# A change to a kernel

A Trainium2 kernel in raw Bass. Each change is traced through the code before it is run; then its result is given, and at the end why.

## The inputs

From the reference program:

~~~python
D_MODEL = 2048
BATCH = 1
SEQ = 256
DEPTH = 1
DEC_BATCH = 8
DEC_SEQ = 4
PAST_LEN = 2048
PAGE_SIZE = 128
N_META = 16
D_CONV = D_MODEL
CONV_W = 3
GLA_HEADS = 4
GLA_DK = D_MODEL // 2 // GLA_HEADS
GLA_DV = D_MODEL // GLA_HEADS
GLA_HK = GLA_HEADS * GLA_DK
GLA_HV = GLA_HEADS * GLA_DV
GATE_RANK = 16
GATE_NORM = 16.0
CHUNK = 64
D_FF = 4 * D_MODEL
ALPHA = (2 * DEPTH) ** 0.25
BETA = (8 * DEPTH) ** -0.25
EPS = 1e-5
SPLITS = (D_CONV, D_CONV, D_CONV, GLA_HK, GLA_HK, GLA_HV, GLA_HV, GATE_RANK, D_MODEL, D_MODEL)
D_IN_PROJ = D_CONV * 3 + GLA_HK * 2 + GLA_HV * 2 + GATE_RANK + D_MODEL * 2
kernel_name = 'gated_conv_gla_hybrid_step'
_drawn_inputs = setup_inputs
def setup_inputs(seed: int = 0) -> dict:
    key = jax.random.key(seed)
    ks = jax.random.split(key, 20)
    f32 = jnp.float32
    n = lambda k, shape, s: jax.random.normal(k, shape, f32) * s
    return {
        'x_prompt': n(ks[0], (BATCH, SEQ, D_MODEL), 1.0),
        'x_sample': n(ks[1], (DEC_BATCH, DEC_SEQ, D_MODEL), 1.0),
        'state_conv': n(ks[2], (DEPTH, DEC_BATCH, CONV_W - 1, D_CONV), 1.0),
        'state_gla': n(ks[3], (DEPTH, DEC_BATCH, GLA_HEADS, GLA_DK, GLA_DV), 1.0),
        'meta': n(ks[4], (N_META, D_MODEL), 1.0),
        'ln_in_w': 1.0 + n(ks[5], (D_MODEL,), 0.02),
        'ln_in_b': n(ks[6], (D_MODEL,), 0.02),
        'w_in': n(ks[7], (DEPTH, D_MODEL, D_IN_PROJ), D_MODEL ** -0.5),
        'conv_w': n(ks[8], (DEPTH, CONV_W, D_CONV), CONV_W ** -0.5),
        'w_a2': n(ks[9], (DEPTH, GATE_RANK, GLA_HK), GATE_RANK ** -0.5),
        'b_a2': n(ks[10], (DEPTH, GLA_HK), 0.1),
        'gn_w': 1.0 + n(ks[11], (DEPTH, GLA_DV), 0.02),
        'w_o': n(ks[12], (DEPTH, D_MODEL, D_MODEL), BETA * D_MODEL ** -0.5),
        'ln1_w': 1.0 + n(ks[13], (DEPTH, D_MODEL), 0.02),
        'ln1_b': n(ks[14], (DEPTH, D_MODEL), 0.02),
        'w1': n(ks[15], (DEPTH, D_MODEL, D_FF), D_MODEL ** -0.5),
        'w2': n(ks[16], (DEPTH, D_FF, D_MODEL), BETA * D_FF ** -0.5),
        'ln2_w': 1.0 + n(ks[17], (DEPTH, D_MODEL), 0.02),
        'ln2_b': n(ks[18], (DEPTH, D_MODEL), 0.02),
    }
def setup_inputs(seed=0):
    import zlib
    import numpy as np
    out = dict(_drawn_inputs(seed))
    spreads = {}
    factors = {'gn_w': 8.0, 'ln1_b': 2.674, 'ln2_w': 2.819, 'ln2_b': 2.841}
    for name, (base, spread) in spreads.items():
        noise = np.random.default_rng([zlib.crc32(name.encode()), seed]).standard_normal(out[name].shape)
        drawn = base * np.exp(spread * noise) if base else spread * noise
        out[name] = __import__('jax').numpy.asarray(drawn.astype(out[name].dtype))
    for name, factor in factors.items():
        out[name] = (out[name] * factor).astype(out[name].dtype)
    return out
~~~

## The kernel

This version passes the check below. Parts that the changes do not touch are left out, as marked.

~~~python
from contextlib import ExitStack
import concourse.bass as bass
from concourse import mybir
F32 = mybir.dt.float32
F32R = mybir.dt.float32r
BF16 = mybir.dt.bfloat16
ALU = mybir.AluOpType
ACT = mybir.ActivationFunctionType
AX_X = mybir.AxisListType.X
P = 128
D = 2048
KT = D // P
META, SEQ = 16, 256
NSEQ, DSEQ = 8, 4
DEC = NSEQ * DSEQ
PROMPT = META + SEQ
T = PROMPT + DEC
N = T - META
HEADS, DK, DV = 4, 256, 512
DT = DK // P
RANK = 16
FF = 4 * D
# ... lines 23 to 26 left out
NB = GW // P
UK = 2
UNITS = KT // UK
SLOTS = 4
HG = 8
# ... lines 32 to 34 left out
TT = 96
NTT = N // TT
FB = FF // D
# ... lines 38 to 40 left out
P_INW, P_INB, P_LW, P_LB, P_BA, P_GN, P_CW = 0, 16, 32, 48, 64, 72, 76
P_ALL = P_CW + CW * KT
LEVELS = [1, 2, 4, 8, 16, 32, 64]
USES = [
# ... lines 45 to 49 left out
BEFORE = [7, 6, 5, 1]
# ... lines 51 to 61 left out
QW = Q_LO + 48
def build(nc, x_prompt, x_sample, state_conv, state_gla, meta, ln_in_w, ln_in_b, w_in, conv_w,
# ... lines 64 to 66 left out
    with ExitStack() as ctx:
        scope = [ctx]
        def sb(name, shape, dt=F32):
            return scope[-1].enter_context(nc.sbuf_tensor(name, shape, dt))
        def sem(name):
            return ctx.enter_context(nc.semaphore(name))
# ... lines 73 to 75 left out
        x_hi = sb("x_hi", [P, KT, T], F32R)
        x_lo = sb("x_lo", [P, KT, T], F32R)
        mix = sb("mix", [P, KT, N])
        ident = sb("ident", [P, P])
        ones = sb("ones", [P, P])
        params = sb("params", [P, P_ALL])
# ... lines 82 to 88 left out
        stage = sb("stage", [P, NB, N])
# ... lines 90 to 99 left out
        def phase(alloc):
            with ExitStack() as inner:
                scope.append(inner)
                got = alloc()
                scope.pop()
            return got
# ... lines 106 to 120 left out
                S=sb("S", [P, DT, DV]), S0=sb("S0", [P, S0_SLOTS, DT, DV]), uD=sb("uD", [P, NB, NSEQ, 6]),
                tails=sb("tails", [P, NB, 18]), ebl=sb("ebl", [P, DT, 11]),
                ss=sb("ss", [P, 3]), rs=sb("rs", [P, 3]), ms=sb("ms", [P, 3]))
        hb = phase(head_buffers)
        lev, eb, kh, bT, qh, prod, ktok, kst, vst = (hb[k] for k in "lev eb kh bT qh prod ktok kst vst".split())
        V, Fs, kt2, kstk, kms, tmpA, wa2h, onT, QK = (hb[k] for k in "V F kt2 kstk kms tmpA wa2h onT QK".split())
        A, B, vtok, vstk, att, S, S0, uD = (hb[k] for k in "A B vtok vstk att S S0 uD".split())
# ... lines 128 to 130 left out
        def state_parts():
            return sb("s_hi", [P, 2, DT, DV], F32R), sb("s_lo", [P, 2, DT, DV], F32R)
        def o2_parts():
            return sb("o2_low", [48, DV]), sb("o2_sum", [48, DV])
        def tail_buffers():
# ... lines 136 to 147 stand in the diff
        gbank = [ctx.enter_context(nc.psum_tensor(f"gbank{n}", [P, 512], F32)) for n in range(4)]
        raw_landed = [sem(f"raw_landed{s}") for s in range(SLOTS)]
        k_landed = [sem(f"k_landed{s}") for s in range(SLOTS)]
        hi_ready = sem("hi_ready")
        lo_ready = sem("lo_ready")
        units_used = sem("units_used")
        bank_full = sem("bank_full")
        bank_free = [sem(f"bank_free{n}") for n in range(NB)]
        g_full = [sem(f"g_full{n}") for n in range(4)]
        g_free = [sem(f"g_free{n}") for n in range(4)]
# ... lines 158 to 178 left out
        dve_step = sem("dve_step")
# ... lines 180 to 215 left out
        m_ready = sem("m_ready")
        tail_stored = sem("tail_stored")
        fhi_ready = sem("fhi_ready")
        f_ready = sem("f_ready")
        x_staged = sem("x_staged")
# ... lines 221 to 226 stand in the diff
        acc_ready = sem("acc_ready")
        sq2_ready = sem("sq2_ready")
        row_scaled = sem("row_scaled")
        rows_seen = sem("rows_seen")
        ln_split = sem("ln_split")
# ... lines 232 to 240 left out
        def banks_full(g, n):
            return NB * g + n + 1
        def bank_frees(g):
            return g + 2
# ... lines 245 to 254 left out
        G_END = [BEFORE[k] + len(USES[k]) * HEADS for k in range(4)]
        WO_G, FF_G = HG * HEADS, HG * HEADS + NB
        LAST_B = FB - 1
        def w1_group(b, j):
            return FF_G + 2 * NB * b + j
# ... lines 260 to 262 left out
        def alone(engine):
            engine.sem_inc(waits_alone, 1)
        PIECES = [(t, slice(q * GW, (q + 1) * GW)) for q in range(D // GW) for t in range(NTT)]
        shift_bank = [*bank, *gbank[0:3]]
        def split_hi(act, g, i, with_k=None):
            s = i % SLOTS
            act.wait_ge(raw_landed[s], landed(g, i))
            if with_k is not None:
                act.wait_ge(k_landed[s], 16 * (2 * with_k + 1 + i // SLOTS))
            if i >= SLOTS:
                act.wait_ge(units_used, (UNITS - 1) * g + i - SLOTS + 1)
            elif not (isinstance(g, int) and g == 0):
                if i < SLOTS - 1:
                    act.wait_ge(units_used, (UNITS - 1) * (g - 1) + i + SLOTS + 1)
                else:
                    act.wait_ge(bank_full, banks_full(g - 1, NB - 1))
            nc.scalar.activation(w_hi[:, s, :, :], raw[:, s, :, :], ACT.Copy).then_inc(hi_ready, 1)
        def split_lo(dve, g, i):
            s = i % SLOTS
            dve.wait_ge(hi_ready, UNITS * g + i + 1)
            nc.vector.tensor_tensor(w_lo[:, s, :, :], raw[:, s, :, :], w_hi[:, s, :, :].bitcast(F32),
                                    ALU.subtract).then_inc(lo_ready, 1)
        def dense_group(pe, g, a_hi, a_lo, cols, operand=None, between=None, after=None, second=None):
            for i in range(UNITS):
                s = i % SLOTS
                pe.wait_ge(lo_ready, SLOTS + UNITS * g + i + 1)
                if operand is not None:
                    pe.wait_ge(*operand(i))
                for n in range(NB):
                    if i == 0:
                        pe.wait_ge(bank_free[n], bank_frees(g - 1))
                    c0, c1 = cols[n]
                    out = bank[n][:, 0:c1 - c0]
                    for kk in range(UK):
                        kt = UK * i + kk
                        if kt == 1 and n == 0 and second is not None:
                            pe.wait_ge(*second)
                        wh, wl = w_hi[:, s, kk, n * P:(n + 1) * P], w_lo[:, s, kk, n * P:(n + 1) * P]
                        nc.tensor.matmul(out, wh, a_hi[:, kt, c0:c1], start=(kt == 0), stop=False)
                        nc.tensor.matmul(out, wh, a_lo[:, kt, c0:c1], start=False, stop=False)
                        last = nc.tensor.matmul(out, wl, a_hi[:, kt, c0:c1], start=False, stop=(kt == KT - 1))
                    if i == UNITS - 1:
                        last.then_inc(bank_full, 1)
                if i < UNITS - 1:
                    last.then_inc(units_used, 1)
                if i == SLOTS - 1 and between is not None:
# ... lines 309 to 324 stand in the diff
        def transpose(out, in_, rows):
            return nc.tensor.transpose(out, in_, ident[0:rows, 0:rows])
        def row_transposes(pe, first, g, free=None):
            for n in range(NB):
                pe.wait_ge(bank_free[n], bank_frees(g))
                for t in range(NTT):
                    if n == 0:
                        pe.wait_ge(*((g_free[t], first(t)) if free is None else free(t)))
                    last = transpose(gbank[t][0:TT, n * P:(n + 1) * P], stage[:, n, t * TT:(t + 1) * TT], P)
# ... lines 334 to 337 left out
        def _(sp):
            sp.dma_start(xrow[0:META, 2, :], x_prompt[0, 2 * P - META:SEQ, :]).then_inc(x_landed[2], 16)
            sp.dma_start(xrow[META:META + DEC, 2, :], x_sample.rearrange("a b d -> (a b) d")).then_inc(x_landed[2], 16)
            sp.dma_start(xrow[0:META, 0, :], meta).then_inc(x_landed[0], 16)
            sp.dma_start(xrow[META:P, 0, 0:D // 2], x_prompt[0, 0:P - META, 0:D // 2]).then_inc(x_landed[0], 16)
            sp.dma_start(xrow[META:P, 0, D // 2:D], x_prompt[0, 0:P - META, D // 2:D]).then_inc(x_half_landed[0], 16)
            sp.dma_start(xrow[:, 1, 0:D // 2], x_prompt[0, P - META:2 * P - META, 0:D // 2]).then_inc(x_landed[1], 16)
            sp.dma_start(xrow[:, 1, D // 2:D], x_prompt[0, P - META:2 * P - META, D // 2:D]).then_inc(x_half_landed[1], 16)
            for src, at, rows in [(ln_in_w, P_INW, 16), (ln_in_b, P_INB, 16), (ln1_w[0], P_LW, 16), (ln1_b[0], P_LB, 16),
                                  (b_a2[0], P_BA, 8), (gn_w[0], P_GN, 4)]:
                sp.dma_start(prow[at:at + rows, :], src.rearrange("(r c) -> r c", c=P)).then_inc(prow_landed, 16)
            sp.dma_start(prow[P_CW:P_ALL, :], conv_w[0].rearrange("w (r c) -> (w r) c", c=P)).then_inc(prow_landed, 16)
            sp.dma_start(wa1[:, :, :], w_in[:, WA:WA + P].rearrange("(k p) c -> p k c", p=P)).then_inc(wa1_landed, 16)
            def load_unit(u, slot, src):
                sp.wait_ge(lo_ready, u + 1)
                alone(sp)
                sp.dma_start(raw[:, slot, :, :], src.rearrange("(k p) c -> p k c", p=P))\
                    .then_inc(raw_landed[slot], 16)
            def load_group(g, w, row0, col):
                for i in range(UNITS):
                    load_unit(UNITS * g + i, i % SLOTS, w[bass.ds(row0 + i * UK * P, UK * P), bass.ds(col, GW)])
            for h in range(HEADS):
                for j, first in enumerate([CC, None, WV, CX, CB, WGA, WG, WGB]):
                    if first is not None:
                        load_group(HG * h + j, w_in, 0, first + h * GW)
                        continue
                    for i in range(UNITS):
                        s, rows = i % SLOTS, slice(i * UK * P, (i + 1) * UK * P)
                        sp.wait_ge(lo_ready, UNITS * (HG * h + j) + i + 1)
                        sp.dma_start(raw[:, s, :, 0:DK], w_in[rows, bass.ds(WQ + h * DK, DK)]
# ... lines 368 to 379 stand in the diff
                a, e = t * TT, (t + 1) * TT
                n_prompt = min(e, SEQ) - a
                sp.dma_start(y_prompt[0, a:a + n_prompt, c], yrow[0:n_prompt, t, c]).then_inc(out_stored, 16)
                if n_prompt < TT:
                    sp.dma_start(y_sample.rearrange("a b d -> (a b) d")[:, c],
                                 yrow[n_prompt:TT, t, c]).then_inc(out_stored, 16)
            sp.wait_ge(out_stored, 16 * (D // GW) * (NTT + 1))
            for s in range(S0_SLOTS):
                sp.wait_ge(s0_stored[s], 1 + 16 * HEADS * len(range(s, NSEQ, S0_SLOTS)))
            sp.wait_ge(S_stored, 1 + 16 * HEADS)
            sp.wait_ge(tail_stored, 1 + 32 * HEADS)
        @block.tensor
        def _(pe):
# ... lines 393 to 473 left out
            def sequences(h, j):
                if j not in PIECE_SEQS:
                    return None
                def after(unit):
# ... lines 478 to 499 left out
            for h in range(HEADS):
                for j in range(HG):
# ... lines 502 to 558 left out
                            last = nc.tensor.matmul(gbank[0][:, :], qh[:, d, :], S[:, d, :], start=False,
                                                    stop=(d == DT - 1))
                        last.then_inc(g_full[0], 1)
                        state_update(h, "s1", ktok[:, 1, :, :], vtok[:, 1, :])
                    if j == 7:
                        rows_to_features(h, 3, "o2T", (lambda n: gbank[3][:, n * 48:(n + 1) * 48],
# ... lines 565 to 589 stand in the diff
            used = [NB + 1, NB, NB]
            def row_bank_free(j):
# ... lines 592 to 598 stand in the diff
            pe.wait_ge(nb_parts_ready, 1)
            for t in range(NTT):
                last = transpose(gbank[3][0:5, t * TT:(t + 1) * TT], nb_parts[0:TT, t, :].bitcast(F32), TT)
            last.then_inc(nb_cols_full, 1)
            pe.wait_ge(nb_cols_ready, 1)
            pe.wait_ge(ln_parts_landed, 16 * 5)
            for m, (t, c) in enumerate(PIECES):
                k = m % len(shift_bank)
                if k == m and k < NB:
                    pe.wait_ge(bank_free[k], bank_frees(END_G))
                elif k == m:
                    pe.wait_ge(row_scaled, NTT * (NB - 1) + k - NB + 1)
# ... lines 611 to 615 left out
        def _(act):
# ... lines 617 to 627 left out
            def normalise_rows(i, rows, count):
                act.wait_ge(row_scale, count)
                nc.scalar.activation(xrow[0:rows, i, :], xrow[0:rows, i, :], ACT.Identity, bias=nbias[0:rows, i:i + 1],
                                     scale=rstd[0:rows, i:i + 1]).then_inc(row_done, 1)
            normalise_rows(0, P, 1)
            act.wait_ge(g_full[0], 1)
            nc.scalar.activation(params[:, :], gbank[0][:, 0:P_ALL], ACT.Copy).then_inc(g_free[0], 1)
            normalise_rows(2, T - 2 * P, 2)
            act.wait_ge(g_full[1], 1)
            nc.scalar.activation(stT[:, :, :], gbank[1][:, 0:16 * KT], ACT.Copy).then_inc(g_free[1], 1)
            act.wait_ge(wa1_landed, 16)
            act.wait_ge(const_ready, 1)
            nc.scalar.activation(wa1_parts[:, :, 0:RANK], wa1[:, :, 0:RANK], ACT.Copy).then_inc(wa1_split, 1)
            act.wait_ge(g_free[0], 1)
            for k in range(KT):
# ... lines 643 to 646 left out
                nc.scalar.activation(hf[:, k % HF_SLOTS, :], gbank[n][:, 0:T], ACT.Identity,
                                     bias=params[:, P_INB + k:P_INB + k + 1],
                                     scale=params[:, P_INW + k:P_INW + k + 1]).then_inc(g_free[n], 1)
# ... lines 650 to 655 left out
            def evacuate(g, dst, func, scale=1.0):
                for n in range(NB):
                    act.wait_ge(bank_full, banks_full(g, n))
                    nc.scalar.activation(dst(n), bank[n][:, 0:dst(n).shape[-1]], func,
                                         scale=(scale if n < DT else 1.0)).then_inc(bank_free[n], 1)
            def normalise(h, c, k, use, rows, summed=None):
                o = gbank[k] if summed is None else summed
                act.wait_ge(g_full[k], g_filled(h, k, use))
                nc.scalar.activation(junk[0:rows, :], o[0:rows, :], ACT.Square,
                                     accum_out=ss[0:rows, c:c + 1]).then_inc(ss_ready, 1)
                act.wait_ge(rs_ready, 3 * h + c + 1)
                if summed is None:
                    act.wait_ge(g_full[2], g_filled(h, 2, f"s{c}"))
                dst = vtok[0:rows, c, :] if summed is None else o2_low[:, :]
                nc.scalar.activation(dst, o[0:rows, :], ACT.Copy,
                                     scale=rs[0:rows, c:c + 1]).then_inc(g_free[k], 1)
# ... lines 672 to 695 left out
            def head(h, final=False):
                for j in range(HG):
                    g = HG * h + j
                    for i in range(SLOTS, UNITS):
# ... lines 700 to 708 left out
                        if j == 3 and i < 7:
                            lv = i - SLOTS
                            act.wait_ge(dist_ready, 7 * h + 4 + lv + 1)
                            nc.scalar.activation(lev[:, lv, :, 0:2 * CHUNK], lev[:, lv, :, 0:2 * CHUNK], ACT.Exp,
                                                 scale=1.0 / 16).then_inc(exp_ready, 1)
# ... lines 714 to 762 left out
                    if j == 0:
                        for d in range(DT):
                            act.wait_ge(g_full[d], g_filled(h, d, f"z{d}"))
                            nc.scalar.activation(lev[:, 2, d, :], gbank[d][:, 0:T], ACT.Identity,
                                                 bias=params[:, bass.ds(P_BA + DT * h + d, 1)]).then_inc(g_free[d], 1)
# ... lines 768 to 770 left out
                        nc.scalar.activation(lev[:, 3, :, :], lev[:, 3, :, :], ACT.Exp, scale=-1.0).then_inc(act_step, 1)
# ... lines 772 to 774 left out
                    if j == 2:
                        act.wait_ge(tail_stored, 32 * h + 1)
                        act.wait_ge(g_full[3], g_filled(h, 3, "kT"))
                        nc.scalar.activation(ktok[:, :, :, :], gbank[3][:, :], ACT.Copy).then_inc(g_free[3], 1)
                    if j == 3:
                        for c, w in enumerate([CHUNK, CHUNK, 48]):
                            act.wait_ge(g_full[c], g_filled(h, c, f"v{c}"))
                            nc.scalar.activation(vtok[0:w, c, :], gbank[c][0:w, :], ACT.Copy).then_inc(g_free[c], 1)
                        act.wait_ge(g_full[3], g_filled(h, 3, "vst"))
                        nc.scalar.activation(vstk[:, :], gbank[3][0:96, :], ACT.Copy).then_inc(g_free[3], 1)
                    if j == 4:
                        act.wait_ge(g_full[3], g_filled(h, 3, "kst"))
                        nc.scalar.activation(kstk[:, :, :], gbank[3][0:96, 0:DK], ACT.Copy).then_inc(g_free[3], 1)
# ... lines 788 to 791 left out
                    if j == 7:
# ... lines 793 to 796 left out
                        act.dma_start(conv_prompt[0, 0, :, bass.ds(h * GW, GW)], tailrow[0:2]).then_inc(tail_stored, 16)
                        act.dma_start(conv_sample[0].rearrange("i c d -> (i c) d")[:, bass.ds(h * GW, GW)],
                                      tailrow[2:18]).then_inc(tail_stored, 16)
                        rows_back(h, 3, "o2T", 48, 0, 2 * CHUNK - META)
            def group_splits(g, first):
                for i in range(first, UNITS):
                    split_hi(act, g, i)
                for i in range(SLOTS - 1):
                    split_hi(act, g + 1, i)
            def next_splits(g):
                for i in range(SLOTS - 1, SLOTS + 1):
                    split_hi(act, g + 1, i)
            for h in range(HEADS - 1):
                head(h)
# ... lines 811 to 820 stand in the diff
                                                bias=params[:, P_LB + f:P_LB + f + 1],
# ... lines 822 to 850 stand in the diff
                for i in range(SLOTS):
                    split_hi(act, g + 1, i)
            for i in range(SLOTS, UNITS):
                split_hi(act, END_G, i)
            act.wait_ge(nb_cols_full, 1)
            nc.scalar.activation(nb_cols[:, :], gbank[3][0:5, 0:N], ACT.Copy).then_inc(nb_cols_ready, 1)
        @block.vector
        def _(dve):
            dve.sem_inc(lo_ready, SLOTS)
            for n in range(NB):
                dve.sem_inc(bank_free[n], 1)
            nc.vector.memset(carry[:, :], 1.0).then_inc(dve_step, 1)
            dve.wait_ge(dve_step, 1)
# ... lines 864 to 869 left out
            for i, rows in enumerate([P, P]):
# ... lines 871 to 875 left out
                last.then_inc(dve_step, 1)
                dve.wait_ge(dve_step, 2 * i + 2)
                nc.vector.bn_aggr(mv[0:rows, i, :], stats_in[0:rows, i, :, :].rearrange("p q s -> p (q s)"))\
                    .then_inc(dve_step, 1)
                dve.wait_ge(dve_step, 2 * i + 3)
# ... lines 881 to 886 left out
            for k in range(KT):
                n = k % X_BANKS
                dve.wait_ge(g_free[n], X_FIRST[n] + k // X_BANKS + 1)
                nc.vector.tensor_copy(x_hi[:, k, :], hf[:, k % HF_SLOTS, :]).then_inc(x_hi_ready, 1)
                if k % 2 == 0:
                    dve.wait_ge(x_hi_ready, k + 1)
                    nc.vector.tensor_tensor(x_lo[:, k, :], hf[:, k % HF_SLOTS, :], x_hi[:, k, :].bitcast(F32),
                                            ALU.subtract).then_inc(x_lo_ready[0], 1)
# ... lines 895 to 956 left out
            HS = 7 + 2 * NB + 4
# ... lines 958 to 962 left out
            def head(h, final=False):
                step = [0]
# ... lines 965 to 1096 left out
            for k in range(2, HEADS):
                if k == HEADS - 1:
                    dve.wait_ge(tail_stored, 1 + 32 * HEADS)
# ... lines 1100 to 1113 left out
            def scale_rows(m):
                c = bass.ds(m * GW, GW)
                for t in range(NTT):
                    nc.vector.tensor_tensor(yrow[0:TT, t, c], gbank[t][0:TT, :], ln_w_row[0:TT, c], ALU.mult)\
                        .then_inc(row_scaled, 1)
            AFTER = STEP0 + HS * HEADS
            def residual(j):
                for n in range(NB):
                    dve.wait_ge(bank_full, banks_full(WO_G + j, n))
                    nc.vector.scalar_tensor_tensor(out=stage[:, n, :], in0=stage[:, n, :], scalar=ALPHA,
                                                   in1=bank[n][:, 0:N], op0=ALU.mult, op1=ALU.add)\
                        .then_inc(bank_free[n], 1)
            def stage_x(j):
# ... lines 1127 to 1132 stand in the diff
            stage_x(0)
            for i in range(SLOTS - 1):
# ... lines 1135 to 1144 stand in the diff
                    split_lo(dve, WO_G + j + 1, i)
# ... lines 1146 to 1156 stand in the diff
                chain(last)
                nc.vector.tensor_scalar(var[0:TT, :], mv[0:TT, :, 1], EPS, None, ALU.add).then_inc(row_stats, 1)
            for t in range(NTT):
                dve.wait_ge(g_free[t], G_END[t] + NB)
            aggregate()
            for t in range(NTT):
                last = nc.vector.tensor_scalar(diag[0:TT, 0, t, :], ident[0:TT, 0:TT], mv[0:TT, t, 0:1], None, ALU.mult)
            last.then_inc(diag_ready, 1)
            dve.wait_ge(row_scale, 3)
            for t in range(NTT):
# ... lines 1167 to 1172 stand in the diff
                a, e = NORM_STEPS[i]
                dve.wait_ge(stage_copied, max(a // NB + 1, NB - 1))
                x = mix[:, a:e, :]
# ... lines 1176 to 1196 stand in the diff
                    dve.wait_ge(f_ready, HEADS + NB * b + j)
# ... lines 1198 to 1207 stand in the diff
                        dve.wait_ge(bank_full, banks_full(g, n))
                        acc = mix[:, bass.ds(NB * j + n, 1), :]
                        nc.vector.tensor_tensor(acc, acc, bank[n][:, 0:N], ALU.add).then_inc(bank_free[n], 1)
                    for i in range(SLOTS - 1, SLOTS + 1):
                        split_lo(dve, g + 1, i)
            up(LAST_B)
            def last_sum(j):
                for n in range(NB):
                    dve.wait_ge(bank_full, banks_full(w2_group(LAST_B, j), n))
                    nc.vector.tensor_tensor(stage[:, n, :], mix[:, bass.ds(NB * j + n, 1), :], bank[n][:, 0:N],
                                            ALU.add).then_inc(bank_free[n], 1)
            used = [NB + 1, NB, NB]
            full2 = [G_END[t] + used[t] for t in range(NTT)]
            g0 = w2_group(LAST_B, 0)
            group_splits(g0, SLOTS - 1)
            last_sum(0)
# ... lines 1224 to 1230 stand in the diff
                scale_rows(j - 1)
                for i in range(SLOTS - 1):
                    split_lo(dve, g0 + j + 1, i)
                last_sum(j)
                split_lo(dve, g0 + j + 1, SLOTS - 1)
            for i in range(SLOTS, UNITS):
                split_lo(dve, END_G, i)
# ... lines 1238 to 1241 left out
            dve.wait_ge(rows_seen, NTT * NB)
# ... lines 1243 to 1249 left out
            nc.vector.tensor_tensor(nb_parts[0:TT, :, 1], nbias[0:TT, :], nb_parts[0:TT, :, 0].bitcast(F32),
                                    ALU.subtract).then_inc(nb_parts_ready, 1)
            dve.wait_ge(row_scaled, NTT * NB)
            for m, (t, c) in enumerate(PIECES):
                y = yrow[0:TT, t, c]
                dve.wait_ge(shift_full, m + 1)
                nc.vector.scalar_tensor_tensor(out=y, in0=y, scalar=rstd[0:TT, t:t + 1],
                                               in1=shift_bank[m % len(shift_bank)][0:TT, :],
                                               op0=ALU.mult, op1=ALU.add).then_inc(yb_ready, 1)
        @block.gpsimd
        def _(pool):
            pstep = [0]
            def seq(ins):
                ins.then_inc(pool_seq, 1)
# ... lines 1264 to 1345 left out
            for h in range(HEADS):
# ... lines 1347 to 1378 left out
                def columns(d, at):
                    flat, step = q_parts[:, d, :, :].rearrange("p a b -> p (a b)"), QW + DSEQ
# ... lines 1381 to 1400 left out
                nc.gpsimd.tensor_tensor(kst[:, :, DEC:2 * DEC], kh[:, :, PROMPT:T], kst[:, :, 0:DEC].bitcast(F32),
                                        ALU.subtract).then_inc(qk_pool, 1)
                pool.wait_ge(bank_free[NB - 1], bank_frees(HG * h + 2))
# ... lines 1404 to 1407 left out
                nc.gpsimd.tensor_tensor(vst[:, :, 2 * DEC:3 * DEC], V[:, :, PROMPT:T], vst[:, :, 0:DEC].bitcast(F32),
                                        ALU.subtract).then_inc(vst_ready, 1)
# ... lines 1410 to 1425 left out
                for j in (5, 6, 7):
                    if j == 7:
                        pool.wait_ge(bank_free[NB - 1], bank_frees(HG * h + 6))
                        nc.gpsimd.tensor_tensor(QK[:, :, 0:N], QK[:, :, 0:N], Fs[:, :, :], ALU.mult)\
# ... lines 1430 to 1432 left out
                            select_keys(h, i + 2)
                    deviation(h, j - 5, 48 if j == 7 else CHUNK)
                    for i in PIECE_SEQS[j]:
                        if i + S0_SLOTS < NSEQ:
                            load_state(h, i + S0_SLOTS)
# ... lines 1438 to 1444 stand in the diff
            inverse_deviation(3)
            pool.wait_ge(bank_free[NB - 1], bank_frees(WO_G + NB - 1))
            nc.gpsimd.tensor_copy(mix[:, KT - NB:KT, :], stage[:, :, :]).then_inc(stage_copied, 1)
            for s in range(S0_SLOTS):
                pool.wait_ge(s0_stored[s], 1 + 16 * HEADS * len(range(s, NSEQ, S0_SLOTS)))
            pool.wait_ge(tail_stored, 1 + 32 * HEADS)
# ... lines 1451 to 1473 stand in the diff
                c = slice(q * GW, (q + 1) * GW)
                nc.gpsimd.tensor_copy(ln_hi[:, c], ln_rows[:, c]).then_inc(ln_split, 1)
            for q in range(NB):
                c = slice(q * GW, (q + 1) * GW)
                pool.wait_ge(ln_split, q + 1)
                nc.gpsimd.tensor_tensor(ln_lo[:, c], ln_rows[:, c], ln_hi[:, c].bitcast(F32), ALU.subtract)\
                    .then_inc(ln_split, 1)
            pool.wait_ge(ln_split, 2 * NB)
            for at, row in enumerate((ln_hi[0:1, :], ln_hi[0:1, :], ln_lo[0:1, :], ln_hi[1:2, :], ln_lo[1:2, :])):
# ... lines 1483 to 1486 left out
_OUTS = [(1, SEQ, D), (NSEQ, DSEQ, D), (1, 1, CW - 1, D), (1, 1, HEADS, DK, DV), (1, NSEQ, CW - 1, D),
# ... lines 1488 to 1503 left out
~~~

## The check

Each version is built for the chip and then run in the instruction-level simulator with its race detector on. The run must end, and the outputs must be finite and agree with the reference within bounds. A version can fail by a data race, a semaphore race, a deadlock, NaN or inf, wrong values, a read of memory that it has not written, or a refusal by the build. The simulator fills memory that was never written with NaN and refuses most reads of bytes that still belong to an earlier tile. The race detector takes semaphore waits and drains, with what follows from them, as order. Queue order serves between TensorE's matmuls and transposes, except in the row-tile case below; on another engine it does not order a compute instruction's write after an earlier compute instruction's read, whatever the distance. It also counts as data races, when nothing orders them, two engines on one PSUM bank and 32-partition quadrant, reads included; two matmuls from different row tiles of one tiling mode into one bank and quadrant; and two Pool instructions in which different Q7 cores both read or both write the same 16 partitions, the cores being counted from each operand's start partition. A wait on an engine's compute instruction covers its earlier compute instructions. Most reads of SBUF or PSUM bytes last written under another tensor's name are refused, padding included.

## Change 1, to the kernel above

~~~diff
--- before.py
+++ after.py
@@ -136,12 +136,12 @@
             return (sb("f_hi", [P, KT, N], F32R), sb("f_lo", [P, KT, N], F32R),
                     sb("pair", [P, 2, NB, N]), sb("diag", [P, 2, NTT, TT]), sb("yrow", [P, NTT, D]),
                     sb("ln_w_row", [P, D]), sb("ln_rows", [2, D]), sb("nb_parts", [P, NTT, 5], F32R),
-                    sb("nb_cols", [5, N], F32R))
+                    sb("nb_cols", [5, N], F32R), sb("wb_cols", [P, NB, 2]))
         s_hi, s_lo = phase(state_parts)
         o2_low, o2_sum = phase(o2_parts)
         scope.pop()
         consts.close()
-        f_hi, f_lo, pair, diag, yrow, ln_w_row, ln_rows, nb_parts, nb_cols = phase(tail_buffers)
+        f_hi, f_lo, pair, diag, yrow, ln_w_row, ln_rows, nb_parts, nb_cols, wb_cols = phase(tail_buffers)
         x_hi_flat, x_lo_flat = (x[:, :, :].rearrange("p k t -> p (k t)") for x in (x_hi, x_lo))
         ln_hi, ln_lo, ln_parts = x_hi_flat[0:2, 0:D], x_hi_flat[0:2, D:2 * D], x_lo_flat[0:5, 0:D]
         bank = [ctx.enter_context(nc.psum_tensor(f"bank{n}", [P, 512], F32)) for n in range(NB)]
@@ -221,6 +221,12 @@
         stage_copied = sem("stage_copied")
         diag_ready = sem("diag_ready")
         norm_ready = sem("norm_ready")
+        rw_hi_ready = sem("rw_hi_ready")
+        rw_ready = sem("rw_ready")
+        up0_cols = sem("up0_cols")
+        mean_copied = sem("mean_copied")
+        up0_scaled = sem("up0_scaled")
+        up0_relu = sem("up0_relu")
         aff_ready = sem("aff_ready")
         x1hi_ready = sem("x1hi_ready")
         x1_ready = [sem("x1_ready_even"), sem("x1_ready_odd")]
@@ -309,16 +315,15 @@
                     between()
                 if after is not None:
                     after(i)
-        NORM_STEPS = [(0, 1), (1, 2)] + [(k, k + UK) for k in range(UK, KT, UK)]
-        def unit_of(step):
-            return NORM_STEPS[step][0] // UK
+        NORM_STEPS = [(k, k + UK) for k in range(0, KT, UK)]
         def x1_count(i):
-            return x1_ready[i % 2], (i // 2 + 1 if i % 2 else i // 2 + (1 if i == 0 else 2))
+            return x1_ready[i % 2], i // 2 + 1
         def split_x1(engine, ops, i):
             kk = slice(*NORM_STEPS[i])
             engine.wait_ge(x1hi_ready, i + 1)
             ops.tensor_tensor(x_lo[:, kk, META:T], mix[:, kk, :], x_hi[:, kk, META:T].bitcast(F32), ALU.subtract)\
-                .then_inc(x1_ready[unit_of(i) % 2], 1)
+                .then_inc(x1_ready[i % 2], 1)
+        RAW = [(META - 2, T)] * NB
         ALL, OUT, MIX = [(0, T)] * NB, [(META, T)] * NB, [(0, N)] * NB
         CONV = [(CONV0, T)] * NB
         GROUP_COLS = [CONV, OUT[:DT] + ALL[DT:], ALL, CONV, OUT, OUT, OUT, OUT]
@@ -368,12 +373,12 @@
                                      .rearrange("(k p) c -> p k c", p=P)).then_inc(raw_landed[s], 16)
                         sp.dma_start(raw[:, s, :, DK:GW], w_in[rows, bass.ds(WK + h * DK, DK)]
                                      .rearrange("(k p) c -> p k c", p=P)).then_inc(k_landed[s], 16)
-            with sp.Fori(0, NB) as j:
+            for j in range(0, NB):
                 load_group(WO_G + j, w_o, 0, j * GW)
-            with sp.Fori(0, FB) as b:
-                with sp.Fori(0, NB) as j:
+            for b in range(0, FB):
+                for j in range(0, NB):
                     load_group(w1_group(b, j), w1, 0, b * D + j * GW)
-                with sp.Fori(0, NB) as j:
+                for j in range(0, NB):
                     load_group(w2_group(b, j), w2, b * D, j * GW)
             for m, (t, c) in enumerate(PIECES):
                 sp.wait_ge(yb_ready, m + 1)
@@ -565,25 +570,32 @@
                                                        lambda n: o2_low[:, n * P:(n + 1) * P]), 48)
             mix_part = lambda i: (f_ready, i // 2 + 1)
             dense_group(pe, WO_G, f_hi, f_lo, MIX, mix_part)
-            with pe.Fori(1, NB) as j:
+            for j in range(1, NB):
                 dense_group(pe, WO_G + j, f_hi, f_lo, MIX, mix_part,
                             between=lambda: row_transposes(pe, lambda t: G_END[t] + j - 1, WO_G + j - 1))
             row_transposes(pe, lambda t: G_END[t] + NB - 1, WO_G + NB - 1)
-            for m, k in enumerate([3, 0]):
-                pe.wait_ge(diag_ready, m + 1)
-                pe.wait_ge(g_free[k], G_END[3] if k == 3 else G_END[0] + NB)
-                for t in range(NTT):
-                    last = nc.tensor.matmul(gbank[k][:, t * TT:(t + 1) * TT], ones[0:TT, :], diag[0:TT, m, t, :],
-                                            start=True, stop=True)
-                last.then_inc(g_full[k], 1)
+            def statistics_spread(i):
+                if i != SLOTS - 2:
+                    return
+                for m, k in enumerate([3, 0]):
+                    pe.wait_ge(diag_ready, m + 1)
+                    pe.wait_ge(g_free[k], G_END[3] if k == 3 else G_END[0] + NB)
+                    for t in range(NTT):
+                        last = nc.tensor.matmul(gbank[k][:, t * TT:(t + 1) * TT], ones[0:TT, :], diag[0:TT, m, t, :],
+                                                start=True, stop=True)
+                    last.then_inc(g_full[k], 1)
             def up(b):
-                with pe.Fori(0, NB) as j:
-                    dense_group(pe, w1_group(b, j), x_hi, x_lo, OUT, x1_count, second=(x1_ready[0], 2))
+                for j in range(0, NB):
+                    if b == 0 and j == 0:
+                        dense_group(pe, FF_G, x_hi, x_lo, RAW, lambda i: (rw_ready, UK * (i + 1)),
+                                    after=statistics_spread)
+                    else:
+                        dense_group(pe, w1_group(b, j), x_hi, x_lo, OUT, x1_count)
             def down_part(b):
                 return lambda i: (f_ready, HEADS + NB * b + i // 2 + 1)
-            with pe.Fori(0, LAST_B) as b:
+            for b in range(0, LAST_B):
                 up(b)
-                with pe.Fori(0, NB) as j:
+                for j in range(0, NB):
                     dense_group(pe, w2_group(b, j), f_hi, f_lo, MIX, down_part(b))
             up(LAST_B)
             dense_group(pe, w2_group(LAST_B, 0), f_hi, f_lo, MIX, down_part(LAST_B))
@@ -592,7 +604,7 @@
                 return lambda t: (row_scaled, NTT * j + t + 1)
             dense_group(pe, w2_group(LAST_B, 1), f_hi, f_lo, MIX, down_part(LAST_B),
                         between=lambda: row_transposes(pe, lambda t: G_END[t] + used[t], w2_group(LAST_B, 0)))
-            with pe.Fori(2, NB) as j:
+            for j in range(2, NB):
                 dense_group(pe, w2_group(LAST_B, j), f_hi, f_lo, MIX, down_part(LAST_B),
                             between=lambda: row_transposes(pe, None, w2_group(LAST_B, j - 1), row_bank_free(j - 2)))
             row_transposes(pe, None, END_G, row_bank_free(NB - 2))
@@ -811,10 +823,16 @@
             head(HEADS - 1, final=True)
             for k in range(2, HEADS):
                 merged_hi(k)
-            with act.Fori(0, NB) as j:
+            for j in range(0, NB):
                 group_splits(WO_G + j, SLOTS)
                 split_hi(act, WO_G + j + 1, SLOTS - 1)
-            for i, (a, e) in enumerate(NORM_STEPS):
+                for n in range(NB):
+                    k = NB * j + n
+                    act.wait_ge(bank_free[n], bank_frees(WO_G + j))
+                    nc.scalar.activation(x_hi[:, k, META:T], stage[:, n, :], ACT.Identity,
+                                         scale=params[:, P_LW + k:P_LW + k + 1]).then_inc(rw_hi_ready, 1)
+            def affine(i):
+                a, e = NORM_STEPS[i]
                 act.wait_ge(norm_ready, i + 1)
                 for f in range(a, e):
                     last = nc.scalar.activation(mix[:, f, :], mix[:, f, :], ACT.Identity,
@@ -822,29 +840,52 @@
                                                 scale=params[:, P_LW + f:P_LW + f + 1])
                 last.then_inc(aff_ready, 1)
                 act.wait_ge(aff_ready, i + 1)
+                if i < UNITS - 1:
+                    act.wait_ge(units_used, (UNITS - 1) * FF_G + i + 1)
+                else:
+                    act.wait_ge(bank_full, banks_full(FF_G, NB - 1))
                 nc.scalar.activation(x_hi[:, a:e, META:T], mix[:, a:e, :], ACT.Copy).then_inc(x1hi_ready, 1)
-                if unit_of(i) == UNITS - 4:
-                    split_hi(act, FF_G, SLOTS)
+            for i in range(SLOTS, UNITS - 1):
+                split_hi(act, FF_G, i)
+            act.wait_ge(g_full[3], G_END[3] + 1)
+            nc.scalar.activation(pair[:, 1, 0, :], gbank[3][:, 0:N], ACT.Copy).then_inc(mean_copied, 1)
+            affine(0)
+            split_hi(act, FF_G, UNITS - 1)
+            affine(1)
+            split_hi(act, FF_G + 1, 0)
+            affine(2)
+            split_hi(act, FF_G + 1, 1)
+            affine(3)
+            split_hi(act, FF_G + 1, 2)
+            for n in range(NB):
+                act.wait_ge(up0_scaled, n + 1)
+                nc.scalar.activation(pair[:, 0, n, :], pair[:, 0, n, :], ACT.Relu, bias=wb_cols[:, n, 1:2], scale=-1.0)\
+                    .then_inc(up0_relu, 1)
+            split_hi(act, FF_G + 1, SLOTS - 1)
+            affine(4)
+            split_hi(act, FF_G + 1, SLOTS)
+            for i in range(5, UNITS):
+                affine(i)
             def relu_group(g):
                 for n in range(NB):
                     act.wait_ge(bank_full, banks_full(g, n))
                     nc.scalar.activation(pair[:, 0, n, :], bank[n][:, 0:N], ACT.Relu).then_inc(bank_free[n], 1)
             def up(b):
-                with act.Fori(0, NB) as j:
+                for j in range(1 if b == 0 else 0, NB):
                     g = w1_group(b, j)
                     group_splits(g, SLOTS + 1)
                     act.wait_ge(sq2_ready, NB * b + j + 1)
                     relu_group(g)
                     next_splits(g)
-            with act.Fori(0, LAST_B) as b:
+            for b in range(0, LAST_B):
                 up(b)
-                with act.Fori(0, NB) as j:
+                for j in range(0, NB):
                     group_splits(w2_group(b, j), SLOTS + 1)
                     next_splits(w2_group(b, j))
             up(LAST_B)
             group_splits(w2_group(LAST_B, 0), SLOTS + 1)
             split_hi(act, w2_group(LAST_B, 1), SLOTS - 1)
-            with act.Fori(1, NB - 1) as j:
+            for j in range(1, NB - 1):
                 g = w2_group(LAST_B, j)
                 for i in range(SLOTS, UNITS):
                     split_hi(act, g, i)
@@ -1127,6 +1168,20 @@
                 f = bass.ds(NB * j, NB)
                 nc.vector.tensor_tensor(stage[:, :, :], x_hi[:, f, META:T].bitcast(F32), x_lo[:, f, META:T].bitcast(F32),
                                         ALU.add).then_inc(x_staged, 1)
+            def weighted_low(j):
+                for n in range(NB):
+                    k = NB * j + n
+                    dve.wait_ge(rw_hi_ready, k + 1)
+                    nc.vector.scalar_tensor_tensor(out=x_lo[:, k, META:T], in0=stage[:, n, :],
+                                                   scalar=params[:, P_LW + k:P_LW + k + 1],
+                                                   in1=x_hi[:, k, META:T].bitcast(F32), op0=ALU.mult, op1=ALU.subtract)\
+                        .then_inc(rw_ready, 1)
+            n_link = [0]
+            def chain(ins):
+                ins.then_inc(dve_step, 1)
+                n_link[0] += 1
+                dve.wait_ge(dve_step, AFTER + n_link[0])
+            ln_columns = params[:, P_LW:P_LW + 2 * KT].rearrange("p (c k) -> p k c", k=KT)
             full1 = [G_END[t] for t in range(NTT)]
             for i in range(SLOTS, UNITS):
                 split_lo(dve, WO_G, i)
@@ -1135,10 +1190,15 @@
                 split_lo(dve, WO_G + 1, i)
             dve.wait_ge(x_staged, 1)
             residual(0)
-            with dve.Fori(1, NB) as j:
+            chain(nc.vector.tensor_copy(x_hi[:, :, META - 2:META], ln_columns))
+            nc.vector.tensor_tensor(x_lo[:, :, META - 2:META], ln_columns, x_hi[:, :, META - 2:META].bitcast(F32),
+                                    ALU.subtract)
+            for j in range(1, NB):
                 for i in range(SLOTS - 1, UNITS):
                     split_lo(dve, WO_G + j, i)
                 row_stats_of(j - 1, lambda t: full1[t] + j)
+                weighted_low(j - 1)
+                dve.wait_ge(rw_ready, NB * j)
                 dve.wait_ge(stage_copied, j)
                 stage_x(j)
                 for i in range(SLOTS - 1):
@@ -1146,11 +1206,6 @@
                 dve.wait_ge(x_staged, j + 1)
                 residual(j)
             row_stats_of(NB - 1, lambda t: full1[t] + NB)
-            n_link = [0]
-            def chain(ins):
-                ins.then_inc(dve_step, 1)
-                n_link[0] += 1
-                dve.wait_ge(dve_step, AFTER + n_link[0])
             def aggregate():
                 for t in range(NTT):
                     last = nc.vector.bn_aggr(mv[0:TT, t, :], stats[0:TT, t, :, :].rearrange("p q s -> p (q s)"))
@@ -1167,6 +1222,9 @@
                 last = nc.vector.tensor_scalar(diag[0:TT, 1, t, :], ident[0:TT, 0:TT], rstd[0:TT, t:t + 1], None, ALU.mult)
             last.then_inc(diag_ready, 1)
             split_lo(dve, FF_G, SLOTS - 1)
+            weighted_low(NB - 1)
+            for i in range(SLOTS, UNITS - 1):
+                split_lo(dve, FF_G, i)
             dve.wait_ge(g_full[3], G_END[3] + 1)
             dve.wait_ge(g_full[0], G_END[0] + NB + 1)
             def normalise(i):
@@ -1176,21 +1234,44 @@
                 chain(nc.vector.tensor_tensor(x, x, gbank[3][:, None, 0:N].to_broadcast([P, e - a, N]), ALU.subtract))
                 nc.vector.tensor_tensor(x, x, gbank[0][:, None, 0:N].to_broadcast([P, e - a, N]), ALU.mult)\
                     .then_inc(norm_ready, 1)
+            def first_up():
+                dve.wait_ge(mean_copied, 1)
+                for n in range(NB):
+                    dve.wait_ge(bank_full, banks_full(FF_G, n))
+                    nc.vector.tensor_copy(wb_cols[:, n, :], bank[n][:, 0:2]).then_inc(up0_cols, 1)
+                    dve.wait_ge(up0_cols, n + 1)
+                    z = pair[:, 0, n, :]
+                    nc.vector.scalar_tensor_tensor(out=z, in0=pair[:, 1, 0, :], scalar=wb_cols[:, n, 0:1],
+                                                   in1=bank[n][:, 2:N + 2], op0=ALU.mult, op1=ALU.subtract)\
+                        .then_inc(bank_free[n], 1)
+                    dve.wait_ge(bank_free[n], bank_frees(FF_G))
+                    nc.vector.tensor_tensor(z, z, gbank[0][:, 0:N], ALU.mult).then_inc(up0_scaled, 1)
             normalise(0)
             normalise(1)
-            for i in range(len(NORM_STEPS)):
-                if unit_of(i) % 2 == 0:
-                    split_x1(dve, nc.vector, i)
-                if i == 1:
-                    normalise(2)
-                if 0 < i < len(NORM_STEPS) - 2:
-                    normalise(i + 2)
-                if unit_of(i) == UNITS - 3:
-                    split_lo(dve, FF_G, SLOTS)
+            split_lo(dve, FF_G, UNITS - 1)
+            normalise(2)
+            normalise(3)
+            split_x1(dve, nc.vector, 0)
+            split_lo(dve, FF_G + 1, 0)
+            split_x1(dve, nc.vector, 2)
+            split_lo(dve, FF_G + 1, 1)
+            first_up()
+            split_lo(dve, FF_G + 1, 2)
+            dve.sem_inc(sq2_ready, 1)
+            dve.wait_ge(up0_relu, NB)
+            nc.vector.tensor_tensor(pair[:, 1, :, :], pair[:, 0, :, :], pair[:, 0, :, :], ALU.mult)\
+                .then_inc(sq2_ready, 1)
+            normalise(4)
+            split_lo(dve, FF_G + 1, SLOTS - 1)
+            normalise(5)
+            normalise(6)
+            split_x1(dve, nc.vector, 4)
+            normalise(7)
+            split_lo(dve, FF_G + 1, SLOTS)
+            split_x1(dve, nc.vector, 6)
             dve.sem_inc(g_free[0], 1)
-            dve.sem_inc(sq2_ready, 1)
             def up(b):
-                with dve.Fori(0, NB) as j:
+                for j in range(1 if b == 0 else 0, NB):
                     g = w1_group(b, j)
                     group_splits(g)
                     dve.wait_ge(bank_free[NB - 1], bank_frees(g))
@@ -1198,10 +1279,10 @@
                     nc.vector.tensor_tensor(pair[:, 1, :, :], pair[:, 0, :, :], pair[:, 0, :, :], ALU.mult)\
                         .then_inc(sq2_ready, 1)
                     split_lo(dve, g + 1, SLOTS)
-            with dve.Fori(0, LAST_B) as b:
+            for b in range(0, LAST_B):
                 up(b)
                 dve.wait_ge(acc_ready, NB)
-                with dve.Fori(0, NB) as j:
+                for j in range(0, NB):
                     g = w2_group(b, j)
                     group_splits(g, SLOTS - 1)
                     for n in range(NB):
@@ -1224,7 +1305,7 @@
             split_lo(dve, g0 + 1, SLOTS - 1)
             dve.wait_ge(lnrow_landed, 16 * 3)
             nc.vector.memset(nb_parts[0:TT, :, 3:5].bitcast(F32), 1.0)
-            with dve.Fori(1, NB - 1) as j:
+            for j in range(1, NB - 1):
                 for i in range(SLOTS, UNITS):
                     split_lo(dve, g0 + j, i)
                 row_stats_of(j - 1, lambda t: full2[t] + j, False)
@@ -1438,7 +1519,7 @@
             def inverse_deviation(m):
                 pool.wait_ge(row_stats, m)
                 nc.gpsimd.tensor_tensor(rstd[0:TT, :], var[0:TT, :], minus_half[0:TT, :], ALU.pow).then_inc(row_scale, 1)
-            with pool.Fori(0, NB - 1) as j:
+            for j in range(0, NB - 1):
                 pool.wait_ge(bank_free[NB - 1], bank_frees(WO_G + j))
                 alone(pool)
                 nc.gpsimd.tensor_copy(mix[:, bass.ds(NB * j, NB), :], stage[:, :, :]).then_inc(stage_copied, 1)
@@ -1451,23 +1532,27 @@
             pool.dma_start(ln_w_row[0:TT, :], ln2_w[0:1, :].to_broadcast([TT, D])).then_inc(lnrow_landed, 16)
             pool.dma_start(ln_rows[0:1, :], ln2_w[0:1, :]).then_inc(lnrow_landed, 16)
             pool.dma_start(ln_rows[1:2, :], ln2_b[0:1, :]).then_inc(lnrow_landed, 16)
-            for i in range(len(NORM_STEPS)):
-                if unit_of(i) % 2:
-                    split_x1(pool, nc.gpsimd, i)
+            def split_square(b, j):
+                pool.wait_ge(sq2_ready, NB * b + j + 2)
+                alone(pool)
+                f = slice(NB * j, NB * (j + 1))
+                nc.gpsimd.tensor_copy(f_hi[:, f, :], pair[:, 1, :, :]).then_inc(fhi_ready, 1)
+                pool.wait_ge(fhi_ready, HEADS + NB * b + j + 1)
+                nc.gpsimd.tensor_tensor(f_lo[:, f, :], pair[:, 1, :, :], f_hi[:, f, :].bitcast(F32), ALU.subtract)\
+                    .then_inc(f_ready, 1)
+            split_x1(pool, nc.gpsimd, 1)
+            split_x1(pool, nc.gpsimd, 3)
+            split_square(0, 0)
+            split_x1(pool, nc.gpsimd, 5)
+            split_x1(pool, nc.gpsimd, 7)
             for k in range(NB):
-                pool.wait_ge(x1_ready[0], k + 2)
+                pool.wait_ge(x1_ready[0], k + 1)
                 pool.wait_ge(x1_ready[1], k + 1)
                 x = mix[:, NB * k:NB * (k + 1), :]
                 nc.gpsimd.tensor_scalar(x, x, ALPHA, None, ALU.mult).then_inc(acc_ready, 1)
-            with pool.Fori(0, FB) as b:
-                with pool.Fori(0, NB) as j:
-                    pool.wait_ge(sq2_ready, NB * b + j + 2)
-                    alone(pool)
-                    f = bass.ds(NB * j, NB)
-                    nc.gpsimd.tensor_copy(f_hi[:, f, :], pair[:, 1, :, :]).then_inc(fhi_ready, 1)
-                    pool.wait_ge(fhi_ready, HEADS + NB * b + j + 1)
-                    nc.gpsimd.tensor_tensor(f_lo[:, f, :], pair[:, 1, :, :], f_hi[:, f, :].bitcast(F32), ALU.subtract)\
-                        .then_inc(f_ready, 1)
+            for b in range(0, FB):
+                for j in range(1 if b == 0 else 0, NB):
+                    split_square(b, j)
             pool.wait_ge(lnrow_landed, 16 * 3)
             pool.wait_ge(f_ready, HEADS + NB * FB)
             for q in range(NB):
~~~

### Trace

1. The diff by hunk. Constants: KT=16, UNITS=8, SLOTS=4, NB=4 (four `gbank`s, BEFORE of four; GW is left out, taken as 512), N=288, T=304, WO_G=32, FF_G=36.
- `tail_buffers`: new `wb_cols` [128,4,2], 32 bytes per partition.
- Six new semaphores: `rw_hi_ready`, `rw_ready`, `up0_cols`, `mean_copied`, `up0_scaled`, `up0_relu`.
- `NORM_STEPS` becomes 8 pairs; `x1_count` = i//2+1; `RAW` = columns 14..304.
- SP: `Fori` loops unrolled.
- PE: unrolled; the statistics matmuls into `gbank[3]`, `gbank[0]` move inside group 36, after unit 2; group 36 waits on `rw_ready`.
- ACT: writes `x_hi[:, k, META:T]` from `stage`; new `affine`; copy of `gbank[3]` to `pair[:,1,0]`; Relu with `wb_cols`; `up(0)` starts at j=1.
- DVE: `weighted_low`, `chain` moved up, `ln_columns` into columns 14:16; `first_up`; new order of normalise and split.
- Pool: `split_square`, `split_x1` for odd steps, `x1_ready[0]` wait k+1.

2. Operands. The RAW output is 290 fp32 columns, inside one 512-column bank. In `first_up` the `scalar_tensor_tensor` has `pair` in SBUF, a pointer scalar in SBUF and one PSUM tensor `bank[n][:, 2:N+2]`. The multiply has one PSUM input, `gbank[0]`. All operands start at partition 0. `ln_columns` is params columns 32..63 viewed [128,16,2], matching `x_hi[:, :, 14:16]`. The total semaphore and SBUF counts cannot be formed from the printed lines.

3. Does ACT's `x_hi` write overtake `stage_x(j)`, which reads it? For j=0, n=0 ACT waits `bank_free[0]` ≥ 34, raised by `residual(0)`. DVE issued that after `wait_ge(x_staged, 1)`. For j=3 the wait is 37, after `x_staged` ≥ 4. PE's head reads of `x_hi` precede `bank_full`, which `residual` waited on. The chain holds.

4. Is `stage` overwritten while ACT or `weighted_low` reads it? `stage_x(j)` follows `dve.wait_ge(rw_ready, NB * j)`: 4, 8, 12. Each `rw_ready` step followed `rw_hi_ready` k+1, so both readers are finished. Pool's copy is covered by `stage_copied` ≥ j.

5. Columns 14:16. `x_hi` is written under `chain`, which waits `dve_step` ≥ AFTER+1 before the subtract reads it. The `x_lo` write carries no increment. PE's first wait is `rw_ready` ≥ 2, raised by later DVE instructions, and a wait on an engine's compute instruction covers its earlier compute instructions. `chain` counts from `n_link`, so the extra link shifts every later value alike.

6. Progress through group 36. ACT's split order is 36:0-3 (loop j=3), 36:4-6, 36:7, 37:0,1,2,3,4, then `group_splits(37, 5)`. DVE's `split_lo` order is the same. PE units 0-2 need `rw_ready` 2, 4, 6, already met. `statistics_spread(2)` needs `diag_ready` 1 and 2, which DVE raises before `split_lo(FF_G, 3)`. `split_hi(36,6)` needs `units_used` ≥ 252+3, raised by unit 2 before the spread. Unit 6 needs `rw_ready` 14 from `weighted_low(3)`, which needs only `rw_hi_ready` 16. Unit 7 needs `split_hi(36,7)`, behind `affine(0)`: `norm_ready` 1 and `units_used` 253, both reachable. `split_x1(dve, 2)` needs `affine(2)`, behind `split_hi(37,0)` at `units_used` 257 (unit 4). No cycle appears.

7. The new ACT read of `gbank[3]`. ACT runs: `split_hi(act, FF_G, 6)`, `act.wait_ge(g_full[3], G_END[3] + 1)`, then `activation(pair[:, 1, 0, :], gbank[3][:, 0:N], ACT.Copy).then_inc(mean_copied, 1)`. DVE runs: `split_lo(FF_G, 4..6)`, `wait_ge(g_full[3], G_END[3] + 1)`, `wait_ge(g_full[0], G_END[0] + NB + 1)`, then `normalise(0)`, whose first instruction reads `gbank[3][:, None, 0:N]`. Both read all 128 partitions of the same bank. Is one ordered after the other?
- DVE after ACT: `dve.wait_ge(mean_copied, 1)` stands only at the top of `first_up()`, which is called after `normalise(0)` to `normalise(3)`. The last ACT instruction DVE has waited on before `normalise(0)` is `split_hi(36,6)`, which precedes the copy.
- Through PE: `g_full[0]` follows `diag_ready` ≥ 2 and `g_free[0]` ≥ G_END[0]+4. DVE itself waited that `g_free` value before `aggregate()`, so it predates `g_full[3]` and therefore the copy.
- Through Pool: `stage_copied` ≥ 3 depends only on `residual`.
- ACT after DVE: the first wait on `norm_ready` is in `affine(0)`, which comes after the copy.
Nothing orders the copy against the subtract of `normalise(0)`, nor that of `normalise(1)`. The first DVE wait that covers the copy is `split_lo(dve, FF_G, 7)`, after both. The Trainium skill, page "PSUM — Partial Sum Buffer", states that two engines on one bank and quadrant collide even when both only read, and the check counts that pairing as a data race.

8. `affine` overwriting `x_hi`. Step i writes k-tiles 2i, 2i+1, read by unit i of group 36. The waits are `units_used` ≥ 252+i+1 for i=0..6 and `bank_full` ≥ 148 for i=7. `weighted_low`'s reads are covered because PE waited `rw_ready` for that unit. `split_x1` writes `x_lo` after `x1hi_ready`, inheriting the order.

9. `first_up`. `wb_cols[:, n]` is written before its read, under `up0_cols` n+1. `bank_free[n]` reaches 38 once, from DVE, since `relu_group(36)` is skipped. ACT's Relu waits `up0_scaled`. The square overwrites `pair[:,1]` after `up0_relu` ≥ 4, which follows every read of the mean. Values: column 0 is Wᵀw, column 1 is Wᵀb, z = (mean·Wᵀw − raw)·rstd, and Relu(−z + Wᵀb) is the intended result.

10. Counts on Pool. `sq2_ready` is 1 from `sem_inc` and 2 from the square; `split_square(0,0)` waits 2, and ACT's j=1 waits 2 before rewriting `pair[:,0]`. For the ALPHA scale, k=0 covers steps 0 and 1, k=3 steps 6 and 7: `x1_ready` ≥ k+1 on both semaphores matches. `pair` is now first written earlier, over head-phase bytes; the layout and their last readers are left out.

11. Weighing. Space, operands and progress showed no fault in the printed lines, and the arithmetic agrees. The one fault found is step 7: ACT's copy of `gbank[3]` and DVE's reads in `normalise(0)` and `normalise(1)` have no semaphore path in either direction. That lack holds on every schedule and is met early in group 36, before any output exists. The forecast is a data race in the form of a PSUM bank conflict on `gbank[3]`.

Verdict before the run: it fails with a data race (chance of passing: 5 in 100).

### Result

The version failed with a data race.

~~~text
PsumBankConflict: PSUM bank conflict (core 0): DVE READ(gbank3) and the earlier Activation READ(gbank3) both use PSUM bank 7, partitions 0-31, and nothing orders them: the earlier instruction is Activation instruction #726 and engine DVE is only synchronized with Activation instructions through #725.
Prior Instruction I-18947 : ACT Activation wait:S[g_full3]>=22 out=[dt.float32@pair_set+1152:[[2304, 128], [1, 288]]] in=[dt.float32@gbank3_set:[[512, 128], [1, 288]], 0, 1, 0] func=ActivationFunctionType.Copy  update:S[mean_copied]++1
Current Instruction I-21427 : DVE TensorTensor wait:S[stage_copied]>=3 out=[dt.float32@mix_set:[[4608, 128], [1, 576]]] in=[dt.float32@mix_set:[[4608, 128], [1, 576]], dt.float32@gbank3_set:[[512, 128], [0, 2], [1, 288]]] op=AluOpType.subtract  update:S[dve_step]++1
~~~

## Trying a fix

Step 7 found this: Activation #726 is the `mean_copied` copy of `gbank[3]`, and the DVE subtract opens `normalise(0)`, synchronized only through #725. The wait on `mean_copied` must precede `normalise(0)`; moved there, it covers every normalise call and `first_up`.

~~~diff
--- before.py
+++ after.py
@@ -1236,5 +1236,4 @@
                     .then_inc(norm_ready, 1)
             def first_up():
-                dve.wait_ge(mean_copied, 1)
                 for n in range(NB):
                     dve.wait_ge(bank_full, banks_full(FF_G, n))
@@ -1247,4 +1246,5 @@
                     dve.wait_ge(bank_free[n], bank_frees(FF_G))
                     nc.vector.tensor_tensor(z, z, gbank[0][:, 0:N], ALU.mult).then_inc(up0_scaled, 1)
+            dve.wait_ge(mean_copied, 1)
             normalise(0)
             normalise(1)
~~~

Every later DVE read of `gbank[3]` now follows ACT's copy, and `first_up` inherits the order for `pair[:, 1, 0, :]`. The copy needs only `split_hi(act, FF_G, 6)` and `g_full[3]`, both reachable without `normalise(0)`, so no deadlock arises. No count or space changes. The remaining risk is a fault later in group 36, such as the first write of `wb_cols` over older bytes, or wrong values; the traced waits make that less likely than a pass. Chance of passing: 82 in 100.

The patched version passed the check.

The pass confirms that moving the one wait cures the fault and that no further fault shows in the check; the patched version was not run on a chip. It adds just the missing order and keeps the whole change. It gives up the chance for `normalise(0)` and `normalise(1)` to begin before the copy ends. DVE could instead make the copy itself, which would remove this ACT read of `gbank[3]`.

## Why change 1 failed

The rule: two engines may not use one PSUM bank and quadrant unordered, even if both only read; the check and the Trainium skill's PSUM page agree. Before the change, PE's wait on `g_free[3]` covered ACT's earlier reads, and ACT's next read, the copy to `nb_cols`, waits for `nb_cols_full`, which PE raises only after its wait for DVE's `nb_parts_ready`.

A chip would be harmed when the reads overlap: that page reports a collision error and mostly wrong data for colliding readers.

The trace in hindsight. Step 7 decided it, with the right pair and cause. The counts in steps 3, 6 and 8 recount correctly (34, 37, 255, 257, 148).

Step 11 is false in "before any output exists": ACT's DMAs to `conv_prompt` and `conv_sample` are issued in each head, and DVE waits for `tail_stored` ≥ 129 ahead of `stage_x(0)`, long before group 36.

Steps 1, 2 and 10 rested on left-out lines: GW taken as 512, the space and semaphore totals, the earlier write of `pair`. The patched version shares all of these and passed, which settles the totals and the write of `pair` for the check; it does not by itself show that GW is 512.

To carry over. When a change adds an access to a PSUM bank, list every access of the other engines to the same bank and quadrants and check that waits order each of them either before or after the new one. A wait that stands only before the instruction that consumes the copied data does not cover the accesses ahead of it. Read against read counts.
